# A change to a kernel

A Trainium2 kernel in raw Bass. Each change is traced through the code before it is run; then its result is given, and at the end why.

## The inputs

From the reference program:

~~~python
D_MODEL = 1024
BATCH = 1
SEQ = 256
DEPTH = 2
DEC_BATCH = 8
DEC_SEQ = 1
PAST_LEN = 1024
PAGE_SIZE = 128
N_A_LAYERS = DEPTH // 2
N_B_LAYERS = DEPTH - N_A_LAYERS
RET_HEADS = D_MODEL // 256
RET_DK = D_MODEL // RET_HEADS
RET_DV = 2 * RET_DK
RET_CHUNK = 128
ROPE_BASE = 10000.0
FOX_HEADS = D_MODEL // 64
FOX_HD = 64
Q_BLOCK = 128
N_GROUPS = 4
EXPERTS_PER_GROUP = 8
N_EXPERTS = N_GROUPS * EXPERTS_PER_GROUP
TOP_K_INNER = 2
D_EXPERT = D_MODEL // 4
EPS = 1e-6
NEG_INF = -1e30
kernel_name = 'yoco_retnet_fox_hmoe_step'
~~~

The reference program's inputs, by name, type and shape:

~~~text
x_prompt: float32 [1, 256, 1024]
x_sample: float32 [8, 1, 1024]
c_prompt: float32 [1, 1024]
c_sample: float32 [8, 1024]
state_ret: float32 [1, 8, 4, 256, 512]
cache_k: float32 [80, 128, 16, 64]
cache_v: float32 [80, 128, 16, 64]
cache_logf: float32 [80, 128, 16]
page_table: int32 [8, 8]
w_mod: float32 [2, 1024, 6144]
b_mod: float32 [2, 6144]
g_mix: float32 [2, 1024]
g_ffn: float32 [2, 1024]
w_ret_in: float32 [1, 1024, 6144]
w_ret_out: float32 [1, 2048, 1024]
g_kv: float32 [1024]
w_kvmod: float32 [1024, 2048]
b_kvmod: float32 [2048]
w_kv: float32 [1024, 2048]
w_f: float32 [1024, 16]
b_f: float32 [16]
w_fq: float32 [1, 1024, 1024]
w_fo: float32 [1, 1024, 1024]
w_rg: float32 [2, 1024, 4]
w_re: float32 [2, 1024, 32]
w_e_gate: float32 [2, 1024, 8192]
w_e_up: float32 [2, 1024, 8192]
w_e_down: float32 [2, 8192, 1024]
g_final: float32 [1024]
~~~

## The kernel

This version passes the check below. Parts that the changes do not touch are left out, as marked.

~~~python
from contextlib import ExitStack
import numpy as np
import concourse.bass as bass
from concourse import mybir
F32 = mybir.dt.float32
I32 = mybir.dt.int32
BF16 = mybir.dt.bfloat16
ALU = mybir.AluOpType
ACT = mybir.ActivationFunctionType
AX = mybir.AxisListType.X
ds = bass.ds
P = 128
D = 1024
KT = D // P
TP, NS = 256, 8
T = TP + NS
NC = 1 + NS
RH, RK, RV = 4, 256, 512
# ... lines 19 to 24 left out
NE = NG * EG
# ... lines 26 to 32 left out
PAIRS = NE // 2
ROWS = 64
WR = ROWS - NS
XW = 10
FAR = XW // 2
# ... lines 38 to 40 left out
S_KVM = S_MOE0 + 3 * NE
S_FQ = S_KVM + 8
# ... lines 43 to 54 stand in the diff
PAGES = 8
AT_G = {0: 12, 1: 13, 2: 14, 3: 15}
# ... lines 57 to 72 left out
V_BMOD, V_BKV, V_GAIN, V_BF = 0, 96, 112, 160
N_VEC = 161
G_MIX0, G_MIX1, G_FFN0, G_FFN1, G_KV, G_FINAL = range(6)
SH1, SC1, GT1, SH2, SC2, GT2 = range(6)
# ... lines 77 to 79 left out
        self.at = {}
    def add(self, key, bank):
        self.at[key] = (bank, self.count[bank])
        self.count[bank] += 1
L = [0, 1, 2, 3]
X0, X1, X2, M = 4, 5, 6, 7
def plan_turns():
    t = Turns()
    def mods(g, lo=0, hi=None):
        for i in range(lo, MODS[g][1] if hi is None else hi):
            t.add(("row", g, i), (X1, X2)[(MODS[g][2] + i) % 2])
        if lo == 0:
            t.add(("mod", g), M)
# ... lines 93 to 144 left out
    for i in range(8):
# ... lines 146 to 149 left out
            t.add("sam_norm", X2)
        t.add(("g", i, 1), L[(2 * i + 1) % 4])
# ... lines 152 to 183 stand in the diff
            t.add(("sorted", l, k), k)
        for p in range(PAIRS):
# ... lines 186 to 194 left out
            if p:
                for k in range(4, KT):
                    t.add(("sum", l, p - 1, k), k)
            for i in range(2):
                t.add(("Y", l, p, i), L[2 + i])
# ... lines 200 to 208 stand in the diff
        mods("m1b", i, i + 1)
    t.add("flogit", X1)
# ... lines 211 to 233 left out
    for b in range(NS):
        t.add(("pv", b), (X0, M)[b % 2])
        for hh in range(2):
            t.add(("pT", hh, b), L[2 + hh])
# ... lines 238 to 246 stand in the diff
class Steps:
    def __init__(self, eng, sem):
        self.eng, self.sem, self.n, self.offset = eng, sem, 0, None
    def step(self, ins):
        ins.then_inc(self.sem, 1)
        self.n += 1
    def wait(self):
        self.eng.wait_ge(self.sem, self.n if self.offset is None else self.offset + self.n)
# ... lines 255 to 260 left out
def build(nc, consts, x_in, c_in, vecs, wsmall, wstream, kcache, vcache, lfcache, ptable, state,
          y_out, sp_out, ss_out, k_out, vp_out, vs_out, lf_out):
    at = plan_turns()
    ctx = ExitStack()
    with ctx:
        def sb(name, shape, dt=F32):
            return ctx.enter_context(nc.sbuf_tensor(name, shape, dt))
        def sem(name):
            return ctx.enter_context(nc.semaphore(name))
# ... lines 270 to 276 left out
        xn = sb("xn", [P, KT, T])
        h = sb("h", [P, KT, T])
        ring = sb("ring", [P, R, SW])
        mod = [sb(f"mod{l}", [P, 48, NC]) for l in range(2)]
        kvmod = sb("kvmod", [P, 16, NC])
        coef = sb("coef", [P, KT, NC])
        coef2 = sb("coef2", [P, KT, NC])
        root = sb("root", [P, T])
        rstd = sb("rstd", [P, T])
        ms = sb("ms", [P, KT, NS])
# ... lines 287 to 291 left out
        arena = sb("arena", [P, arena_cols])
# ... lines 293 to 337 left out
        me = Region(0)
        act_g = me.take(FF)
        aff = me.take(FF)
        aff_T = me.take(2, P)
# ... lines 342 to 347 stand in the diff
        gates = me.take(2 * TP)
        match = me.take(2 * TP)
        G = me.take(2, T)
        sg = me.take(PAIRS + FAR)
# ... lines 352 to 360 left out
        first, number = rf[:, 2 * NE:3 * NE], rf[:, 3 * NE:4 * NE]
# ... lines 362 to 364 left out
        place_of = me.take(2, TC)
        key_of = me.take(2, TC)
        more = me.take(NE)
        upto_more = me.take(2, 16 + NE)
# ... lines 369 to 374 stand in the diff
        far_val = me.take(3, XW, rows=1)
        fx = Region(0)
        n2 = fx.take(KT, T)
        fq = fx.take(KT, T)
        fk = fx.take(KT, T)
        fo = n2
# ... lines 381 to 424 left out
        x_loaded = sem("x_loaded")
# ... lines 426 to 431 left out
        state_out = [sem(f"state_out{r}") for r in range(SB)]
# ... lines 433 to 445 left out
        pick_ready = sem("pick_ready")
# ... lines 447 to 455 left out
        far_moved = [sem(f"far_moved{l}") for l in range(2)]
        far_steps = [sem(f"far_steps{l}") for l in range(2)]
        past_ready = sem("past_ready")
        cond_ready = sem("cond_ready")
# ... lines 460 to 466 stand in the diff
        dve_steps = sem("dve_steps")
# ... lines 468 to 483 left out
        p_raw = sem("p_raw")
# ... lines 485 to 490 stand in the diff
        ident, ones = c_("ident"), c_("ones")
        gain = [vec[:, V_GAIN + 8 * g:V_GAIN + 8 * g + 8] for g in range(6)]
# ... lines 493 to 504 left out
        def slot(n, rows=KT):
            return home(n)[0].rearrange("p (k c) -> p k c", k=rows)
        def result(eng, key):
            b, n = at[key]
            eng.wait_ge(filled[b], n + 1)
            return bank[b]
        def free(key):
            return drained[at[key][0]]
        def moved(eng, key):
            b, n = at[key]
            eng.wait_ge(drained[b], n + 1)
# ... lines 516 to 519 left out
        def bc(ap, shape):
            return ap.to_broadcast(shape)
        block = ctx.enter_context(nc.Block())
        @block.sync
        def _(sp):
# ... lines 525 to 533 left out
            def stream(lo, hi):
# ... lines 535 to 540 left out
                for n in range(lo + laps * R, hi):
                    sp.wait_ge(slot_used, n - R + 1)
                    sp.dma_start(ring[:, n % R, :], wstream[n]).then_inc(slot_in[n % R], 16)
            for n in range(R, S_RET + 2):
                sp.wait_ge(slot_used, n - R + 1)
                sp.dma_start(ring[:, n % R, :], wstream[n]).then_inc(slot_in[n % R], 16)
            rest_of_constants()
            stream(S_RET + 2, S_MOE1)
            for n in range(S_MOE1, S_MOE1 + RL):
                if n < S_MOE1 + R:
                    sp.wait_ge(slot_used, n - R + 1)
                elif n == S_MOE1 + R:
                    result(sp, ("pv", NS - 1))
                to, arrived, _ = home(n)
                sp.dma_start(to, wstream[n]).then_inc(arrived, 16)
            laps = 3 * NE // RL - 1
            with sp.Fori(0, laps) as lap:
                for n in range(S_MOE1 + RL, S_MOE1 + 2 * RL):
                    sp.wait_ge(slot_used, lap * RL + (n - RL + 1))
                    to, arrived, _ = home(n)
                    sp.dma_start(to, wstream[ds(lap * RL + n, 1)].rearrange("a p n -> p (a n)")).then_inc(arrived, 16)
            for n in range(S_MOE1 + (laps + 1) * RL, SLOTS):
# ... lines 563 to 568 stand in the diff
            pool.wait_ge(ids_in, 16)
# ... lines 570 to 578 left out
            for p in range(NS * RH // 2):
# ... lines 580 to 583 left out
                for u in (2 * p, 2 * p + 1):
                    pool.dma_start(ss_out[state_of(u)], st(u)).then_inc(state_out[u % SB], 16)
                for u in (2 * p, 2 * p + 1):
                    if u + SB < NS * RH:
                        pool.wait_ge(state_out[u % SB], 16 * (u // SB + 1))
                        pool.dma_start(st(u), state[state_of(u + SB)]).then_inc(state_in[u % SB], 16)
            def page_of(j):
                return pool.value_load(page_ids[0:1, ds(j, 1)], min_val=0, max_val=kcache.shape[0] - 1)
            def load_page(cache, r, page_id):
                pool.dma_start(page[:, r, :], cache[ds(page_id, 1)].rearrange("a p n -> p (a n)")) \
# ... lines 594 to 600 stand in the diff
            def far_weights(l):
# ... lines 602 to 643 left out
            for r in range(SB):
                pool.wait_ge(state_out[r], 16 * len(range(r, NS * RH, SB)))
        @block.tensor
        def _(pe):
            first_of_slot = [False]
            def mm(out, w, rhs, start, stop, done=None):
                ins = nc.tensor.matmul(out, w, rhs, start=start, stop=stop, skip_group_check=True)
                if first_of_slot[0]:
                    ins.then_inc(slot_used, 1)
                    first_of_slot[0] = False
                elif done is not None:
                    ins.then_inc(done, 1)
            def take_slot(n):
                _, arrived, count = home(n)
                pe.wait_ge(arrived, count)
                first_of_slot[0] = n > 0
            def begin(key):
                b, n = at[key]
                if n > 0:
                    pe.wait_ge(drained[b], n)
                return bank[b], filled[b]
            def rms(r):
                ps, full = begin(("rms", r))
# ... lines 667 to 676 stand in the diff
            def mod_turn(g, i):
                moved(pe, ("row", g, i))
                if i == 0:
                    mod_ps[g] = begin(("mod", g))
                ps, full = mod_ps[g]
                for m in range(2):
                    ins = nc.tensor.matmul(ps[:, (2 * i + m) * NC:(2 * i + m + 1) * NC],
                                           mrow[:, (MODS[g][2] + i) % 2, m * P:(m + 1) * P],
                                           c_("fold")[:, 0:NC], start=True, stop=True)
# ... lines 686 to 695 stand in the diff
                        mm(ps[rows, 0:256], cs[:, k, :], w[:, k, :], k < MG, k >= KT - MG,
                           full if k == KT - 1 else None)
                    if i:
                        mod_turn(g, i - 1)
                    if i == n - 1:
                        mod_turn(g, i)
# ... lines 702 to 706 left out
            pe.wait_ge(h_ready, 1)
# ... lines 708 to 807 left out
            def head_output(hd):
# ... lines 809 to 812 left out
                sc = at_sb[:, hd % 2, :]
# ... lines 814 to 857 left out
            for n in range(4):
                outs = []
                for half in range(2):
                    j = S_RO + 2 * n + half
                    pe.wait_ge(o_ready, 4 + 4 * half)
                    take_slot(j)
                    w = slot(j)
                    for m in range(2):
                        if half == 0:
                            outs.append(begin(("rout", n, m)))
                        ps, full = outs[m]
                        for k in range(KT):
# ... lines 870 to 888 stand in the diff
                ps, full = begin(("logitsT", l))
# ... lines 890 to 894 left out
                for c in range(TC):
                    for i in range(2):
                        ps, full = begin(("ht", l, c, i))
                        for k in range(4):
# ... lines 899 to 905 stand in the diff
                ps, full = begin(("count", l))
                for c in range(TC):
                    mm(ps[0:NE, 0:P], chosen[:, 2, c, :], ones, c == 0, c == TC - 1, full if c == TC - 1 else None)
                moved(pe, ("count", l))
                ps, full = begin(("place", l))
                for c in range(TC):
                    out = ps[:, c * NE:(c + 1) * NE]
                    for b in range(c):
                        mm(out, ones, chosen[:, 2, b, :], b == 0, False)
# ... lines 915 to 921 stand in the diff
                for c in range(TC):
# ... lines 923 to 943 left out
                def add_rows(p, ks):
                    if ks[0] == 0:
                        moved(pe, ("Y", l, p, 0))
                        moved(pe, ("Y", l, p, 1))
                        pe.wait_ge(match_ready, PAIRS * l + p + 1)
                    for k in ks:
                        ps, full = begin(("sum", l, p, k))
                        mm(ps[:, 0:T], y_sb[:, k * P:(k + 1) * P], G[:, p % 2, :], True, True, full)
                for p in range(PAIRS):
# ... lines 953 to 975 left out
                    for q in range(2):
# ... lines 977 to 980 left out
                        for i in range(2):
                            ps, full = outs[i]
                            for e in range(2):
                                rows = slice(ROWS * e, ROWS * e + ROWS)
# ... lines 985 to 990 stand in the diff
                    with pe.Fori(0, FAR) as i:
                        pe.wait_ge(far_moved[l], i * 5 + 1)
# ... lines 993 to 1001 left out
                        pe.wait_ge(far_moved[l], i * 5 + 2)
# ... lines 1003 to 1005 left out
                        pe.wait_ge(far_moved[l], i * 5 + 3)
# ... lines 1007 to 1014 left out
                        pe.wait_ge(far_moved[l], i * 5 + 4)
# ... lines 1016 to 1033 stand in the diff
            def strip(s):
                return slice(MW * s, MW * s + MW)
# ... lines 1036 to 1167 left out
            pe.wait_ge(o_rows_ready, 1)
            ps, full = begin("oT")
# ... lines 1170 to 1181 stand in the diff
                if scale is None:
                    return nc.scalar.activation(out, in_, ACT.Copy)
                return nc.scalar.activation(out, in_, ACT.Copy, scale=scale)
            act.wait_ge(cond_in, 16)
            act.wait_ge(cond_zero, 1)
            nc.scalar.activation(cs[:, :, 0:NC], coef[:], ACT.Silu).then_inc(cond_ready, 1)
            eps = c_("eps")
            def mods(g, lo=0, hi=None):
# ... lines 1190 to 1206 stand in the diff
                act.wait_ge(state_in[u % SB], 16 * (u // SB + 1))
                copy(st(u), st(u), GAMMA[u // NS]).then_inc(state_scaled, 1)
            def sample_rows(hd):
                ps = result(act, ("os", hd))
                copy(osb, ps[:]).then_inc(free(("os", hd)), 1)
            def head_square(hd):
# ... lines 1213 to 1215 left out
                nc.scalar.activation(squares, oret[:, 4 * hd:4 * hd + 4, 0:TP], ACT.Square).then_inc(o_squared, 1)
# ... lines 1217 to 1223 left out
            for i in range(8):
                for c in range(2):
                    ps = result(act, ("v", i, c))
                    copy(vtok[:, c, i * 256:(i + 1) * 256], ps[:, 0:256]).then_inc(free(("v", i, c)), 1)
# ... lines 1228 to 1253 left out
            for i in range(8):
# ... lines 1255 to 1263 left out
                if i == 5:
                    root_s = norm_s[:, 0, :, :]
                    moved(act, "sam_norm")
                    nc.scalar.activation(root_s, root_s, ACT.Sqrt, bias=eps, scale=1.0 / RV).then_inc(sam_rooted, 1)
# ... lines 1268 to 1282 stand in the diff
                    for i in range(2):
# ... lines 1284 to 1296 stand in the diff
                nc.scalar.activation(r4[:, 4, :, :], r4[:, 0, :, :], ACT.Exp)
                nc.scalar.activation(r1[:, 7, :], r1[:, 6, :], ACT.Exp).then_inc(route_e, 1)
                for k in range(KT):
                    ps = result(act, ("sorted", l, k))
                    copy(x_sorted[:, k, 0:PICKS], ps[:]).then_inc(free(("sorted", l, k)), 1)
                for p in range(PAIRS):
                    ps = result(act, ("GU", l, p))
                    nc.scalar.activation(act_g, ps[:, 0:FF], ACT.Silu).then_inc(silu_ready, 1)
                    if p == 0:
                        ps = result(act, ("spread", l, 1))
                        copy(gates, ps[:]).then_inc(free(("spread", l, 1)), 1)
                    ps = result(act, ("aT", l, p))
# ... lines 1309 to 1322 stand in the diff
                    copy(fq[:, 2 * i + m, :], ps[:, 0:T], HD ** -0.5).then_inc(free(("fq", i, m)), 1)
# ... lines 1324 to 1327 left out
            nc.scalar.activation(fz[:, 3, :], fz[:, 2, :], ACT.Ln, bias=1.0).then_inc(f_exp, 1)
            for i in range(4):
                for m in range(2):
                    ps = result(act, ("fk", i, m))
                    copy(fk[:, 2 * i + m, :], ps[:, 0:T]).then_inc(free(("fk", i, m)), 1)
# ... lines 1333 to 1336 left out
            act.dma_start(k_out, fk).then_inc(stored, 16)
            for i in range(4):
                for c in range(2):
                    ps = result(act, ("fv", i, c))
                    copy(fv[:, c, i * 256:(i + 1) * 256], ps[:, 0:256]).then_inc(free(("fv", i, c)), 1)
# ... lines 1342 to 1346 left out
            nc.scalar.activation(sum3[:, 2:3], most3[:, 2:3], ACT.Exp, bias=sneg).then_inc(past_exp, 1)
            moved(act, ("fv", 3, 0))
            moved(act, ("fv", 3, 1))
            act.dma_start(vp_out, fv).then_inc(stored, 16)
# ... lines 1351 to 1354 left out
            def head_exp(b):
                for hh in range(2):
# ... lines 1357 to 1359 left out
                    nc.scalar.activation(p_sb[:, hh, P:3 * P], s_sb[:, hh, P:3 * P], ACT.Exp,
                                         bias=hneg[:, hh, 1:2], accum_out=hsum[:, hh, 1:2]).then_inc(p_raw, 1)
            ps = result(act, ("pastT", 0))
            copy(pT_past[:, 0:4, :], ps[:].rearrange("p (g n) -> p g n", g=4)).then_inc(free(("pastT", 0)), 1)
            for b in range(NS):
                head_exp(b)
                for hh in range(2):
                    ps = result(act, ("pT", hh, b))
# ... lines 1368 to 1378 stand in the diff
        def _(dve):
            own_steps = Steps(dve, dve_steps)
            step, wait = own_steps.step, own_steps.wait
            tt, stt, tsc = nc.vector.tensor_tensor, nc.vector.scalar_tensor_tensor, nc.vector.tensor_scalar
# ... lines 1383 to 1385 left out
            def add_bias(g, parts):
                ps = result(dve, ("mod", g))
                at_col = 0
                for out, v0 in parts:
                    tiles = out.shape[1]
                    ins = tt(out, ps[:, at_col:at_col + tiles * NC].rearrange("p (t c) -> p t c", c=NC),
                             bc(vec[:, v0:v0 + tiles].unsqueeze(2), [P, tiles, NC]), ALU.add)
                    at_col += tiles * NC
                ins.then_inc(free(("mod", g)), 1)
                moved(dve, ("mod", g))
            def normalise(r):
                moved(dve, ("rms", r))
# ... lines 1398 to 1406 stand in the diff
                    tsc(out[:, k, 0:TP], xn[:, k, 0:TP], cf[:, k, 0:1], sh[:, k, 0:1], ALU.mult, ALU.add)
                wait()
                tt(out[:, :, TP:T], out[:, :, TP:T], sh[:, :, 1:NC], ALU.add).then_inc(h_ready, 1)
# ... lines 1410 to 1412 left out
            dve.wait_ge(h_ready, 1)
# ... lines 1414 to 1509 left out
            def head_scale(hd):
                tiles = slice(4 * hd, 4 * hd + 4)
# ... lines 1512 to 1516 left out
            def gated(i):
                tiles = slice(2 * i, 2 * i + 2)
# ... lines 1519 to 1559 left out
            def residual(name, gate):
                for n in range(4):
                    for m in range(2):
                        t = 2 * n + m
# ... lines 1564 to 1574 stand in the diff
                wait()
                step(tt(is_max, v, bc(best[0].unsqueeze(2), [P, 3, n]), ALU.is_equal))
# ... lines 1577 to 1580 left out
                wait()
# ... lines 1582 to 1588 stand in the diff
                    dve.wait_ge(sp_stored, 16 * RH)
                else:
                    dve.wait_ge(stored, 32)
                    dve.wait_ge(lf_stored, 16)
                step(nc.vector.memset(lg, 0.0))
# ... lines 1594 to 1602 stand in the diff
                moved(dve, ("logitsT", l))
# ... lines 1604 to 1725 left out
                gate = mod[l][:, 8 * GT2:8 * GT2 + 8, :]
                def add_rows(p):
                    for k in range(KT):
                        ps = result(dve, ("sum", l, p, k))
                        step(tt(ms[:, k, :], ps[:, TP:T], gate[:, k, 1:NC], ALU.mult))
                        stt(x[:, k, 0:TP], ps[:, 0:TP], gate[:, k, 0:1], x[:, k, 0:TP], ALU.mult, ALU.add) \
# ... lines 1732 to 1737 stand in the diff
                for p in range(2):
                    take_windows(p)
                for p in range(PAIRS):
                    ps = result(dve, ("GU", l, p))
                    dve.wait_ge(silu_ready, PAIRS * l + p + 1)
# ... lines 1743 to 1745 left out
                    if p == 0:
# ... lines 1747 to 1749 left out
                        nc.vector.tensor_copy(sg[:, 0:PAIRS], ps[:, 0:PAIRS]).then_inc(free(("sample_gates", l)), 1)
# ... lines 1751 to 1753 left out
                    else:
                        add_rows(p - 1)
# ... lines 1756 to 1765 stand in the diff
                        for e in range(2):
# ... lines 1767 to 1771 left out
                        tt(aff, bank[0][:, FF:2 * FF], act_g, ALU.mult).then_inc(far_moved[l], 1)
                        dve.wait_ge(far_product[l], i * 5 + 3)
                        nc.vector.tensor_copy(aff_T, bank[1][:, 0:2 * P].rearrange("p (m n) -> p m n", m=2)) \
                            .then_inc(far_moved[l], 1)
# ... lines 1776 to 1778 left out
                        ins.then_inc(far_moved[l], 1)
# ... lines 1780 to 1785 left out
                        tt(x[:, :, TP:T], x[:, :, TP:T], ms[:], ALU.add).then_inc(far_moved[l], 1)
# ... lines 1787 to 1802 stand in the diff
            step(nc.vector.memset(qa, 0.0))
            moved(dve, ("fq", 3, 0))
            moved(dve, ("fq", 3, 1))
# ... lines 1806 to 1819 left out
            tsc(fz[:, 0, :], ps[0:FH, 0:T], vec[0:FH, V_BF:V_BF + 1], None, ALU.add).then_inc(free("flogit"), 1)
            moved(dve, "flogit")
            stt(fz[:, 1, :], fz[:, 0, :], -1.0, fz[:, 0, :], ALU.mult, ALU.min).then_inc(f_neg, 1)
            dve.wait_ge(f_exp, 2)
            stt(fz[:, 1, :], fz[:, 0, :], 0.0, fz[:, 3, :], ALU.min, ALU.subtract).then_inc(logf_ready, 1)
# ... lines 1825 to 1938 left out
            residual("fout", mod[1][:, 8 * GT1:8 * GT1 + 8, :])
            dve.wait_ge(stored, 32)
# ... lines 1941 to 1949 stand in the diff
        a, n = CONST[name]
# ... lines 1951 to 1984 left out
    pair = np.arange(PAIRS + FAR)
    put("rowkey", np.where(row[:, None] < WR, WR * (2 * pair[None, :] + i[:, None] // ROWS) + row[:, None], -1))
    put("mask", row[:, None] == WR + np.arange(NS)[None, :])
    for half in range(2):
# ... lines 1989 to 1998 left out
def column_slots(w):
    return w.reshape(KT, P, -1, 256).transpose(2, 1, 0, 3).reshape(-1, P, SW)
def weight_stream(w_mod, w_kvmod, w_ret_in, w_ret_out, w_kv, w_fq, w_fo, w_gate, w_up, w_down):
    s = np.empty((SLOTS, P, SW), np.float32)
    m0, m1, kvm = column_slots(w_mod[0]), column_slots(w_mod[1]), column_slots(w_kvmod)
    s[S_M0A:S_M0A + 8] = m0[0:8]
    s[S_M0B:S_M0B + 4] = m0[8:12]
    s[S_RET:S_RET + 24] = column_slots(w_ret_in)
    s[S_M0C:S_M0C + 8] = m0[12:20]
    s[S_RO:S_RO + 8] = w_ret_out.reshape(2, KT, P, 4, 256).transpose(3, 0, 2, 1, 4).reshape(8, P, SW)
# ... lines 2009 to 2018 stand in the diff
        m[:, 0:4] = gu.transpose(3, 0, 2, 1, 4, 5, 6).reshape(PAIRS, 4, P, SW)
        m[:, 4:6] = w_down[l].reshape(PAIRS, 2, 2, P, D).transpose(0, 2, 3, 1, 4).reshape(PAIRS, 2, P, SW)
    return s
def kernel(x_prompt, x_sample, c_prompt, c_sample, state_ret, cache_k, cache_v, cache_logf, page_table,
# ... lines 2023 to 2038 left out
    ins = {
        "consts": constants(),
        "x_in": features(np.concatenate([a["x_prompt"][0], a["x_sample"][:, 0]])),
        "c_in": features(np.concatenate([a["c_prompt"], a["c_sample"]])),
        "vecs": vectors,
        "wsmall": np.concatenate(small, 1),
# ... lines 2045 to 2072 left out
    sp = r["sp_out"].transpose(0, 2, 1, 3).reshape(1, 1, RH, RK, RV)
    ss = r["ss_out"].transpose(0, 2, 1, 3).reshape(1, NS, RH, RK, RV)
    return (y[None, :TP], y[TP:, None], sp, ss, k[None, :TP], vp, lf[None, :TP], k[TP:, None], vs, lf[TP:, None])
~~~

## The check

Each version is built for the chip and then run in the instruction-level simulator with its race detector on. The run must end, and the outputs must be finite and agree with the reference within bounds. A version can fail by a data race, a semaphore race, a deadlock, NaN or inf, wrong values, a read of memory that it has not written, or a refusal by the build. The simulator fills memory that was never written with NaN and refuses most reads of bytes that still belong to an earlier tile.

## Change 1, to the kernel above

~~~diff
--- before.py
+++ after.py
@@ -43,12 +43,17 @@
 S_M1B = S_FQ + 1
 S_KV = S_FQ + 8
 S_FO = S_KV + 8
-S_M1C = S_FO + 4
-S_M1D = S_M1C + 8
+S_M1C = S_FO + 1
+S_M1D = S_FO + 12
 S_MOE1 = S_M1D + 4
 SLOTS = S_MOE1 + 3 * NE
 MODS = {"m0a": (S_M0A, 8, 0, 1), "m0b": (S_M0B, 4, 8, 1), "m0c": (S_M0C, 8, 12, 1), "m0d": (S_M0D, 12, 20, 1),
         "kvm": (S_KVM, 8, 32, 1), "m1b": (S_M1B, 4, 40, 2), "m1c": (S_M1C, 8, 44, 1), "m1d": (S_M1D, 4, 52, 1)}
+def mod_slot(g, i):
+    first, _, _, apart = MODS[g]
+    if g == "m1c":
+        return first + (3 * (i // 2) + i % 2 if i < 4 else i + 3)
+    return first + apart * i
 SB = 8
 AT_V = {3: 0, 4: 1, 5: 2, 6: 3, 7: 4}
 AT_HEAD = {0: (5, 6), 1: (7, 8), 2: (9, 10), 3: (11,)}
@@ -152,32 +157,28 @@
         if i in AT_G:
             rows(AT_G[i])
     mods("m0c")
+    t.add(("rms", 1), X0)
     for n in range(4):
         for m in range(2):
             t.add(("rout", n, m), L[(2 * n + m) % 4])
     def moe(l):
         if l == 0:
-            mods("m0d", 0, 2)
+            mods("m0d", 0, 5)
         else:
-            mods("m1c", 0, 3)
-        t.add(("rms", 1 + 2 * l), X0)
-        if l == 0:
-            mods("m0d", 2, 8)
-        else:
-            mods("m1c", 3)
+            mods("m1c", 4)
         t.add(("logits", l), X1)
         t.add(("logitsT", l), X1)
         for c in range(TC):
             for i in range(2):
                 t.add(("ht", l, c, i), L[2 * c + i])
         if l == 0:
-            mods("m0d", 8, 10)
+            mods("m0d", 5, 9)
         else:
             mods("m1d", 0, 2)
         t.add(("count", l), X2)
         t.add(("place", l), X0)
         if l == 0:
-            mods("m0d", 10)
+            mods("m0d", 9)
         else:
             mods("m1d", 2)
         for k in range(KT):
@@ -200,9 +201,8 @@
         for k in range(KT):
             t.add(("sum", l, PAIRS - 1, k), 4 + k % 4)
     moe(0)
-    mods("kvm", 0, 2)
     t.add(("rms", 2), X0)
-    mods("kvm", 2)
+    mods("kvm")
     for i in range(4):
         for m in range(2):
             t.add(("fq", i, m), L[(2 * i + m) % 4])
@@ -238,9 +238,12 @@
         t.add(("po", b), L[0])
         if b + 1 < NS:
             head_scores(b + 1)
+    t.add(("rms", 3), X0)
     for n in range(4):
         for m in range(2):
             t.add(("fout", n, m), L[(2 * n + m) % 4])
+        if n < 2:
+            mods("m1c", 2 * n, 2 * n + 2)
     moe(1)
     t.add(("rms", 4), X0)
     return t.at
@@ -342,6 +345,7 @@
         xw = me.take(2, KT, 2 * ROWS)
         x_sorted = me.take(KT, PICKS + WR)
         y_sb = me.take(D)
+        sq_at = me.at
         h_tok = me.take(TC, D)
         pick = me.take(TC, PICKS)
         keys = me.take(2 * TP)
@@ -369,6 +373,7 @@
         before_more = me.take(NE)
         far_base = me.take(NE)
         count_T = me.take(P, rows=NE)
+        sq_last = arena[:, sq_at:sq_at + KT * T].rearrange("p (k n) -> p k n", k=KT)
         sample_w = me.take(2, NE, rows=NS)
         far_of = me.take(2, XW, NE, rows=1)
         far_part = me.take(3, XW * NE, rows=1).rearrange("p r (j e) -> p r j e", j=XW)
@@ -460,7 +465,11 @@
         cond_zero = sem("cond_zero")
         squared = sem("squared")
         h_ready = sem("h_ready")
-        x_ready = sem("x_ready")
+        x_pair = sem("x_pair")
+        sq_pair = sem("sq_pair")
+        xn_tile = sem("xn_tile")
+        h_tile = sem("h_tile")
+        far_squared = [sem(f"far_squared{l}") for l in range(2)]
         o_squared = sem("o_squared")
         o_rooted = sem("o_rooted")
         o_ready = sem("o_ready")
@@ -485,6 +494,7 @@
         p_ready = sem("p_ready")
         sp_stored = sem("sp_stored")
         stored = sem("stored")
+        y_stored = sem("y_stored")
         def c_(name, rows=P):
             a, n = CONST[name]
             return cst[0:rows, a:a + n]
@@ -563,6 +573,10 @@
                 sp.wait_ge(slot_used, n - RL + 1)
                 to, arrived, _ = home(n)
                 sp.dma_start(to, wstream[n]).then_inc(arrived, 16)
+            for i in range(KT // 2):
+                sp.wait_ge(h_tile, 3 * KT + 2 * i + 2)
+                sp.dma_start(y_out[:, 2 * i:2 * i + 2, :], h[:, 2 * i:2 * i + 2, :]).then_inc(y_stored, 16)
+            sp.wait_ge(y_stored, 16 * (KT // 2))
         @block.gpsimd
         def _(pool):
             pool.dma_start(page_ids[:], ptable).then_inc(ids_in, 16)
@@ -594,7 +608,7 @@
                     .then_inc(page_in[r], 16)
             for r in range(SB):
                 pool.wait_ge(state_out[r], 16 * len(range(r, NS * RH, SB)))
-            pool.wait_ge(x_ready, 1)
+            pool.wait_ge(pick_ready, 1)
             pool.wait_ge(sp_stored, 16 * RH)
             for r in range(PAGES):
                 load_page(kcache, r, page_of(r))
@@ -667,10 +681,20 @@
                 pe.wait_ge(squared, r + 1)
                 for k in range(KT):
                     mm(ps[:, 0:T], ones, xn[:, k, :], k == 0, k == KT - 1, full if k == KT - 1 else None)
-            def columns(key, n, m, src):
+            rms_ps = {}
+            def rms_pair(r, i, sq):
+                if i == 0:
+                    rms_ps[r] = begin(("rms", r))
+                ps, full = rms_ps[r]
+                pe.wait_ge(sq_pair, 4 * (r - 1) + i + 1)
+                for k in (2 * i, 2 * i + 1):
+                    mm(ps[:, 0:T], ones, sq[:, k, :], k == 0, k == KT - 1, full if k == KT - 1 else None)
+            def columns(key, n, m, src, tiles=None):
                 w = slot(n)
                 ps, full = begin(key)
                 for k in range(KT):
+                    if tiles is not None:
+                        pe.wait_ge(h_tile, tiles + k + 1)
                     mm(ps[:, 0:T], w[:, k, m * P:(m + 1) * P], src[:, k, :], k == 0, k == KT - 1,
                        full if k == KT - 1 else None)
             mod_ps = {}
@@ -686,10 +710,10 @@
                 if i == MODS[g][1] - 1:
                     ins.then_inc(full, 1)
             def mods(g, lo=0, hi=None):
-                first, n, _, apart = MODS[g]
+                n = MODS[g][1]
                 for i in range(lo, n if hi is None else hi):
-                    take_slot(first + apart * i)
-                    w = slot(first + apart * i)
+                    take_slot(mod_slot(g, i))
+                    w = slot(mod_slot(g, i))
                     ps, full = begin(("row", g, i))
                     for k in range(KT):
                         rows = slice(k % MG * MW, k % MG * MW + MW)
@@ -870,19 +894,21 @@
                             mm(ps[:, 0:T], w[:, k, m * P:(m + 1) * P], oret[:, half * KT + k, :],
                                half == 0 and k == 0, half == 1 and k == KT - 1,
                                full if half == 1 and k == KT - 1 else None)
+                    if half == 0 and n:
+                        rms_pair(1, n - 1, xn)
             def moe(l, base):
                 if l == 0:
                     mods("m0d", 0, 2)
                 else:
-                    mods("m1c", 0, 3)
-                rms(1 + 2 * l)
+                    mods("m1c", 4, 6)
+                rms_pair(1 + 2 * l, 3, xn)
                 if l == 0:
-                    mods("m0d", 2, 8)
+                    mods("m0d", 2, 5)
                 else:
-                    mods("m1c", 3)
-                pe.wait_ge(h_ready, 2 + 3 * l)
+                    mods("m1c", 6)
                 ps, full = begin(("logits", l))
                 for k in range(KT):
+                    pe.wait_ge(h_tile, 2 * KT * l + k + 1)
                     mm(ps[0:36, 0:T], w_r[l][:, k, :], h[:, k, :], k == 0, k == KT - 1,
                        full if k == KT - 1 else None)
                 moved(pe, ("logits", l))
@@ -899,7 +925,7 @@
                             ins = nc.tensor.transpose(ps[:, k * P:(k + 1) * P], h[:, 4 * i + k, c * P:(c + 1) * P], ident)
                         ins.then_inc(full, 1)
                 if l == 0:
-                    mods("m0d", 8, 10)
+                    mods("m0d", 5, 9)
                 else:
                     mods("m1d", 0, 2)
                 pe.wait_ge(chosen_ready, l + 1)
@@ -915,7 +941,7 @@
                     mm(out, c_("upto")[:, 0:P], chosen[:, 2, c, :], c == 0, True)
                 mm(ps[:, 2 * NE:4 * NE], count_T, c_("before", NE), True, True, full)
                 if l == 0:
-                    mods("m0d", 10)
+                    mods("m0d", 9)
                 else:
                     mods("m1d", 2)
                 pe.wait_ge(pick_ready, l + 1)
@@ -985,6 +1011,8 @@
                                 mm(ps[rows, :], aff_T[:, q, rows], w[:, e, i * 512:(i + 1) * 512], q == 0, q == 1,
                                    full if q * e else None)
                 add_rows(PAIRS - 1, range(KT))
+                for i in range(3):
+                    rms_pair(2 + 2 * l, i, sq_last)
                 with pe.If(further(pe, l) > 0):
                     for k in range(4, KT):
                         moved(pe, ("sum", l, PAIRS - 1, k))
@@ -1016,18 +1044,19 @@
                         for k in range(KT):
                             mm(bank[k][:, 0:T], y_sb[:, k * P:(k + 1) * P], G[:, 0, :], True, True,
                                far_product[l] if k == KT - 1 else None)
-                    pe.wait_ge(far_moved[l], 5 * FAR)
+                    pe.wait_ge(far_squared[l], 1)
+                    for k in range(6):
+                        mm(rms_ps[2 + 2 * l][0][:, 0:T], ones, sq_last[:, k, :], k == 0, False)
             moe(0, S_MOE0)
             mods("kvm", 0, 2)
-            rms(2)
+            rms_pair(2, 3, sq_last)
             mods("kvm", 2)
-            pe.wait_ge(h_ready, 3)
             for i in range(4):
                 take_slot(S_FQ + 2 * i)
                 for m in range(2):
-                    columns(("fq", i, m), S_FQ + 2 * i, m, h)
+                    columns(("fq", i, m), S_FQ + 2 * i, m, h, KT if i + m == 0 else None)
                 mods("m1b", i, i + 1)
-            pe.wait_ge(h_ready, 4)
+            pe.wait_ge(h_ready, 2)
             ps, full = begin("flogit")
             for k in range(KT):
                 mm(ps[0:FH, 0:T], w_f[:, k, :], n2[:, k, :], k == 0, k == KT - 1, full if k == KT - 1 else None)
@@ -1170,12 +1199,17 @@
             mm(ps[:, 0:P], o_rows.rearrange("p u d -> p (u d)"), ident, True, True, full)
             moved(pe, "oT")
             moved(pe, ("po", NS - 1))
+            fo_at = (0, 3, 6, 7)
             for n in range(4):
-                take_slot(S_FO + n)
+                take_slot(S_FO + fo_at[n])
                 for m in range(2):
-                    columns(("fout", n, m), S_FO + n, m, fo)
+                    columns(("fout", n, m), S_FO + fo_at[n], m, fo)
+                    if n and m == 0:
+                        rms_pair(3, n - 1, xn)
+                if n < 2:
+                    mods("m1c", 2 * n, 2 * n + 2)
             moe(1, S_MOE1)
-            rms(4)
+            rms_pair(4, 3, sq_last)
         @block.scalar
         def _(act):
             def copy(out, in_, scale=None):
@@ -1190,17 +1224,23 @@
                 for i in range(lo, MODS[g][1] if hi is None else hi):
                     ps = result(act, ("row", g, i))
                     copy(mrow[:, (MODS[g][2] + i) % 2, :], ps[:, 0:256]).then_inc(free(("row", g, i)), 1)
-            def rms(r):
-                if r == 0:
-                    act.wait_ge(x_loaded, 16)
-                else:
-                    act.wait_ge(x_ready, r)
-                nc.scalar.activation(xn[:], x[:], ACT.Square).then_inc(squared, 1)
+            def square_pair(r, i, sq):
+                act.wait_ge(x_pair, 4 * (r - 1) + i + 1)
+                pair = slice(2 * i, 2 * i + 2)
+                nc.scalar.activation(sq[:, pair, :], x[:, pair, :], ACT.Square).then_inc(sq_pair, 1)
+            def rms_root(r):
                 ps = result(act, ("rms", r))
                 nc.scalar.activation(root[:], ps[:, 0:T], ACT.Sqrt, bias=eps, scale=1.0 / D) \
                     .then_inc(free(("rms", r)), 1)
+            def prompt_tiles(r, cf, sh):
+                for k in range(KT):
+                    act.wait_ge(xn_tile, KT * (r - 1) + k + 1)
+                    nc.scalar.activation(h[:, k, 0:TP], xn[:, k, 0:TP], ACT.Identity, bias=sh[:, k, 0:1],
+                                         scale=cf[:, k, 0:1]).then_inc(h_tile, 1)
             act.wait_ge(consts_in, 32)
-            rms(0)
+            act.wait_ge(x_loaded, 16)
+            nc.scalar.activation(xn[:], x[:], ACT.Square).then_inc(squared, 1)
+            rms_root(0)
             mods("m0a")
             mods("m0b")
             def scale_state(u):
@@ -1268,15 +1308,23 @@
             mods("m0c")
             def moe(l):
                 if l == 0:
+                    act.wait_ge(state_out[SB - 1], 16 * len(range(SB - 1, NS * RH, SB)))
+                    for i in range(3):
+                        square_pair(1, i, xn)
                     mods("m0d", 0, 2)
-                    act.wait_ge(state_out[SB - 1], 16 * len(range(SB - 1, NS * RH, SB)))
                 else:
-                    mods("m1c", 0, 3)
-                rms(1 + 2 * l)
+                    square_pair(3, 0, xn)
+                    mods("m1c", 2, 4)
+                    square_pair(3, 1, xn)
+                    square_pair(3, 2, xn)
+                    mods("m1c", 4, 6)
+                square_pair(1 + 2 * l, 3, xn)
+                rms_root(1 + 2 * l)
                 if l == 0:
-                    mods("m0d", 2, 8)
+                    mods("m0d", 2, 5)
                 else:
-                    mods("m1c", 3)
+                    mods("m1c", 6)
+                prompt_tiles(1 + 2 * l, coef, mod[l][:, 8 * SH2:8 * SH2 + 8, :])
                 ps = result(act, ("logits", l))
                 copy(lgT, ps[0:36, 0:T]).then_inc(free(("logits", l)), 1)
                 for c in range(TC):
@@ -1284,13 +1332,13 @@
                         ps = result(act, ("ht", l, c, i))
                         copy(h_tok[:, c, i * 512:(i + 1) * 512], ps[:]).then_inc(free(("ht", l, c, i)), 1)
                 if l == 0:
-                    mods("m0d", 8, 10)
+                    mods("m0d", 5, 9)
                 else:
                     mods("m1d", 0, 2)
                 ps = result(act, ("count", l))
                 copy(count_T, ps[0:NE, 0:P]).then_inc(free(("count", l)), 1)
                 if l == 0:
-                    mods("m0d", 10)
+                    mods("m0d", 9)
                 else:
                     mods("m1d", 2)
                 act.wait_ge(route_x, l + 1)
@@ -1309,14 +1357,21 @@
                     copy(aff_T, ps[:, 0:2 * P].rearrange("p (m n) -> p m n", m=2)).then_inc(free(("aT", l, p)), 1)
                     ps = result(act, ("Y", l, p, 0))
                     copy(y_sb[:, 0:512], ps[:]).then_inc(free(("Y", l, p, 0)), 1)
+                for i in range(3):
+                    square_pair(2 + 2 * l, i, sq_last)
                 with act.If(further(act, l) > 0):
                     with act.Fori(0, FAR) as i:
                         act.wait_ge(far_product[l], i * 5 + 2)
                         nc.scalar.activation(act_g, bank[0][:, 0:FF], ACT.Silu).then_inc(far_silu[l], 1)
+                    act.wait_ge(far_moved[l], 5 * FAR)
+                    nc.scalar.activation(sq_last[:, 0:6, :], x[:, 0:6, :], ACT.Square).then_inc(far_squared[l], 1)
             moe(0)
+            square_pair(2, 3, sq_last)
             mods("kvm", 0, 2)
-            rms(2)
-            mods("kvm", 2)
+            rms_root(2)
+            mods("kvm", 2, 5)
+            prompt_tiles(2, coef2, mod[1][:, 8 * SH1:8 * SH1 + 8, :])
+            mods("kvm", 5)
             for i in range(4):
                 for m in range(2):
                     ps = result(act, ("fq", i, m))
@@ -1368,11 +1423,14 @@
                     copy(pT_sb[:, hh, :], ps[:, 0:3 * P]).then_inc(free(("pT", hh, b)), 1)
                 ps = result(act, ("po", b))
                 copy(fo[:, b, 0:TP], ps[:, 0:TP]).then_inc(free(("po", b)), 1)
+            mods("m1c", 0, 2)
             moe(1)
-            rms(4)
-            act.wait_ge(h_ready, 6)
-            act.dma_start(y_out, h[:]).then_inc(stored, 16)
-            act.wait_ge(stored, 16 * 3)
+            square_pair(4, 3, sq_last)
+            rms_root(4)
+            for k in range(KT):
+                act.wait_ge(xn_tile, 3 * KT + k + 1)
+                copy(h[:, k, :], xn[:, k, :], gain[G_FINAL][:, k:k + 1]).then_inc(h_tile, 1)
+            act.wait_ge(stored, 16 * 2)
             act.wait_ge(lf_stored, 16)
             act.wait_ge(vs_stored, 16)
         @block.vector
@@ -1398,9 +1456,23 @@
                 step(nc.vector.reciprocal(rstd[:], root[:]))
                 wait()
                 step(tt(xn[:], x[:], bc(rstd[:].unsqueeze(1), [P, KT, T]), ALU.mult))
+            def scaling(cf, g, table, scale):
+                step(stt(cf[:], table[:, 8 * scale:8 * scale + 8, :], 1.0, bc(gain[g].unsqueeze(2), [P, KT, NC]),
+                         ALU.add, ALU.mult))
+            def normalise_tiles(r, cf, sh):
+                moved(dve, ("rms", r))
+                step(nc.vector.reciprocal(rstd[:], root[:]))
+                wait()
+                step(tt(xn[:, :, TP:T], x[:, :, TP:T], bc(rstd[:, TP:T].unsqueeze(1), [P, KT, NS]), ALU.mult))
+                wait()
+                step(tt(h[:, :, TP:T], xn[:, :, TP:T], cf[:, :, 1:NC], ALU.mult))
+                wait()
+                step(tt(h[:, :, TP:T], h[:, :, TP:T], sh[:, :, 1:NC], ALU.add))
+                for k in range(KT):
+                    tt(xn[:, k, 0:TP], x[:, k, 0:TP], rstd[:, 0:TP], ALU.mult).then_inc(xn_tile, 1)
             def modulate(out, cf, g, table, shift, scale):
-                sh, sc = table[:, 8 * shift:8 * shift + 8, :], table[:, 8 * scale:8 * scale + 8, :]
-                step(stt(cf[:], sc, 1.0, bc(gain[g].unsqueeze(2), [P, KT, NC]), ALU.add, ALU.mult))
+                sh = table[:, 8 * shift:8 * shift + 8, :]
+                scaling(cf, g, table, scale)
                 wait()
                 step(tt(out[:, :, TP:T], xn[:, :, TP:T], cf[:, :, 1:NC], ALU.mult))
                 for k in range(KT):
@@ -1564,11 +1636,13 @@
                         ps = result(dve, (name, n, m))
                         stt(x[:, t, 0:TP], ps[:, 0:TP], gate[:, t, 0:1], x[:, t, 0:TP], ALU.mult, ALU.add)
                         tt(ms[:, t, :], ps[:, TP:T], gate[:, t, 1:NC], ALU.mult).then_inc(free((name, n, m)), 1)
-                moved(dve, (name, 3, 0))
-                moved(dve, (name, 3, 1))
-                tt(x[:, :, TP:T], x[:, :, TP:T], ms[:], ALU.add).then_inc(x_ready, 1)
+                    moved(dve, (name, n, 0))
+                    moved(dve, (name, n, 1))
+                    pair = slice(2 * n, 2 * n + 2)
+                    tt(x[:, pair, TP:T], x[:, pair, TP:T], ms[:, pair, :], ALU.add).then_inc(x_pair, 1)
+            add_bias("m0c", [(mod[0][:, 24:40, :], V_BMOD + 24)])
+            scaling(coef, G_FFN0, mod[0], SC2)
             residual("rout", mod[0][:, 8 * GT1:8 * GT1 + 8, :])
-            add_bias("m0c", [(mod[0][:, 24:40, :], V_BMOD + 24)])
             def first_max(v, most, is_max, weight, first, best):
                 n = v.shape[2]
                 step(nc.vector.tensor_reduce(best[0], v, AX, ALU.max))
@@ -1582,7 +1656,10 @@
                 step(tt(most, weight, bc(best[1].unsqueeze(2), [P, 3, n]), ALU.is_equal))
                 wait()
             def moe(l):
-                normalise(1 + 2 * l)
+                if l == 1:
+                    add_bias("m1c", [(mod[1][:, 24:40, :], V_BMOD + 72)])
+                    scaling(coef, G_FFN1, mod[1], SC2)
+                normalise_tiles(1 + 2 * l, coef, mod[l][:, 8 * SH2:8 * SH2 + 8, :])
                 if l == 0:
                     for r in range(SB):
                         dve.wait_ge(state_out[r], 16 * len(range(r, NS * RH, SB)))
@@ -1594,9 +1671,7 @@
                 step(nc.vector.memset(x_sorted[:, :, PICKS:], 0.0))
                 step(nc.vector.memset(upto_more[:, :, 0:16], 0.0))
                 step(nc.vector.memset(sg[:, PAIRS:], 0.0))
-                if l == 1:
-                    add_bias("m1c", [(mod[1][:, 24:40, :], V_BMOD + 72)])
-                modulate(h, coef, G_FFN0 + l, mod[l], SH2, SC2)
+                wait()
                 ps = result(dve, ("logitsT", l))
                 nc.vector.tensor_copy(lg[:, 0:2, :], ps[:, 0:72].rearrange("p (c n) -> p c n", c=2))
                 nc.vector.tensor_copy(lg[0:NS, 2, :], ps[0:NS, 72:108]).then_inc(free(("logitsT", l)), 1)
@@ -1732,6 +1807,20 @@
                             .then_inc(free(("sum", l, p, k)), 1)
                     wait()
                     step(tt(x[:, :, TP:T], x[:, :, TP:T], ms[:], ALU.add))
+                def add_last_rows(p):
+                    for k in range(KT):
+                        ps = result(dve, ("sum", l, p, k))
+                        step(tt(ms[:, k, :], ps[:, TP:T], gate[:, k, 1:NC], ALU.mult))
+                        stt(x[:, k, 0:TP], ps[:, 0:TP], gate[:, k, 0:1], x[:, k, 0:TP], ALU.mult, ALU.add) \
+                            .then_inc(free(("sum", l, p, k)), 1)
+                        if k % 2:
+                            pair = slice(k - 1, k + 1)
+                            wait()
+                            ins = tt(x[:, pair, TP:T], x[:, pair, TP:T], ms[:, pair, :], ALU.add)
+                            if k < KT - 1:
+                                ins.then_inc(x_pair, 1)
+                            else:
+                                step(ins)
                 wait()
                 for k in range(KT):
                     moved(dve, ("sorted", l, k))
@@ -1756,10 +1845,11 @@
                     match_rows(p % 2, c_("rowkey")[:, p:p + 1], sg[:, p:p + 1], own_steps, match_ready)
                     ps = result(dve, ("Y", l, p, 1))
                     nc.vector.tensor_copy(y_sb[:, 512:D], ps[:]).then_inc(free(("Y", l, p, 1)), 1)
-                add_rows(PAIRS - 1)
+                add_last_rows(PAIRS - 1)
                 with dve.If(further(dve, l) > 0):
                     for k in range(4, KT):
                         moved(dve, ("sum", l, PAIRS - 1, k))
+                    dve.wait_ge(sq_pair, 4 * (1 + 2 * l) + 3)
                     far_own = Steps(dve, far_steps[l])
                     with dve.Fori(0, FAR) as i:
                         far_own.enter(i, 2 + KT + 1)
@@ -1787,16 +1877,17 @@
                         far_own.leave(FAR)
                     dve.wait_ge(far_moved[l], 5 * FAR)
                 wait()
-                tsc(ms[:, 0, 0:1], ms[:, 0, 0:1], 0.0, None, ALU.mult).then_inc(x_ready, 1)
+                tsc(ms[:, 0, 0:1], ms[:, 0, 0:1], 0.0, None, ALU.mult).then_inc(x_pair, 1)
             moe(0)
-            normalise(2)
+            scaling(coef2, G_MIX1, mod[1], SC1)
+            normalise_tiles(2, coef2, mod[1][:, 8 * SH1:8 * SH1 + 8, :])
             step(nc.vector.memset(n2s, 0.0))
             step(nc.vector.memset(lf_rep, 0.0))
             step(nc.vector.tensor_copy(only_bf, c_("negeye")))
-            modulate(h, coef2, G_MIX1, mod[1], SH1, SC1)
             add_bias("kvm", [(kvmod[:], V_BKV)])
+            dve.wait_ge(xn_tile, 2 * KT)
             modulate(n2, coef, G_KV, kvmod, 0, 1)
-            dve.wait_ge(h_ready, 4)
+            dve.wait_ge(h_ready, 2)
             nc.vector.tensor_copy(n2s[:, :, 0:NS], n2[:, :, TP:T]).then_inc(n2s_ready, 1)
             half = [slice(64 * r, 64 * r + 64) for r in range(2)]
             step(nc.vector.memset(qz_cols, 0.0))
@@ -1941,9 +2032,11 @@
             dve.wait_ge(vs_stored, 16)
             dve.wait_ge(lf_stored, 16)
             moe(1)
-            normalise(4)
+            moved(dve, ("rms", 4))
+            step(nc.vector.reciprocal(rstd[:], root[:]))
             wait()
-            tt(h[:], xn[:], bc(gain[G_FINAL].unsqueeze(2), [P, KT, T]), ALU.mult).then_inc(h_ready, 1)
+            for k in range(KT):
+                tt(xn[:, k, :], x[:, k, :], rstd[:], ALU.mult).then_inc(xn_tile, 1)
 def constants():
     c = np.zeros((P, N_CONST), np.float32)
     def put(name, value):
@@ -2009,10 +2102,10 @@
     s[S_M0D:S_M0D + 12] = np.concatenate([m0[20:24], m1[0:8]])
     s[S_KVM:S_KVM + 8] = kvm
     s[S_FQ:S_FQ + 8] = np.stack([column_slots(w_fq), m1[8:12]], 1).reshape(8, P, SW)
-    s[S_M1C:S_M1C + 8] = m1[12:20]
+    s[[mod_slot("m1c", i) for i in range(8)]] = m1[12:20]
     s[S_M1D:S_M1D + 4] = m1[20:24]
     s[S_KV:S_KV + 8] = column_slots(w_kv)
-    s[S_FO:S_FO + 4] = column_slots(w_fo)
+    s[[S_FO, S_FO + 3, S_FO + 6, S_FO + 7]] = column_slots(w_fo)
     for l, base in ((0, S_MOE0), (1, S_MOE1)):
         m = s[base:base + 3 * NE].reshape(PAIRS, 6, P, SW)
         gu = np.stack([w[l].reshape(4, 2, P, PAIRS, 2, FF) for w in (w_gate, w_up)], 5)
~~~

### Trace

1. The diff, hunk by hunk.
- Slot map: m1c is interleaved with w_fo over S_FO..S_FO+11, and `mod_slot` is added.
- `plan_turns`: rms 1 and rms 3 are placed before rout and fout, rms 2 before kvm, and the m0d/m1c splits change.
- Arena: `sq_last` is 8*264 = 2112 columns at `sq_at`, over `h_tok` and what follows it.
- Semaphores: `x_ready` becomes `x_pair`. New ones are `sq_pair`, `xn_tile`, `h_tile`, `far_squared` and `y_stored`.
- SP stores y in four pieces. Pool waits on `pick_ready`.
- PE: `rms_pair`, tile waits, a redo after the far loop.
- ScalarE: `square_pair`, `rms_root`, `prompt_tiles`, a moved `state_out[SB - 1]` wait, final scaling.
- VectorE: `scaling`, `normalise_tiles`, `add_last_rows`, moved `add_bias` calls.
- Host: stream indices.

2. Does the stream order match PE? `mod_slot("m1c", i)` gives S_FO+1, +2, +4, +5, +8, +9, +10, +11. w_fo is at +0, +3, +6, +7. PE takes 0; 1,2; 3; 4,5; 6; 7; then 8..11. That is ascending, so the `slot_used` arithmetic holds. S_M1D = S_FO+12 as before. The host writes the same indices. In rout and fout, `rms_pair` comes after a column matmul of the slot, so it never takes the `first_of_slot` increment.

3. Do bank turns agree? For m0d the plan is 0-4, logits, 5-8, count, 9-11. PE and ScalarE both use 0-1, 2-4, 5-8, 9-11. Base 20 is even, so row 4 uses X1 before logits, and row 5 uses X2. For m1c: 0-1, 2-3, then 4-7 before logits. On X0, rms 1 is begun at rout n=1 and rms 3 at fout n=1, and the interleaved rows use X1/X2 and their folds M. An open rms group therefore shares its bank with no other `start=True`. Bank order matches.

4. Counts of `x_pair`. rout gives 4. `add_last_rows` gives 3 (k=1,3,5) and the closing `tsc` the fourth: 8. fout reaches 12, layer 1 reaches 16. `square_pair(r, i)` waits for 4(r-1)+i+1: 1..4, 5..8, 9..12, 13..16. `xn_tile` and `h_tile` reach 8, 16, 24, 32. Logits wait for 16l+k+1, fq for 8+k+1, SP for 24+2i+2. `h_ready` now gets 1 from the first modulate and 2 from n2, and the visible waits are 1 and 2. Counts match.

5. Can rout deadlock? PE at n=1 waits `sq_pair` 1, which needs `x_pair` 1. VectorE reaches it after `add_bias("m0c")`, whose matmuls PE issued before rout. ScalarE has copied the m0c rows and waits only on a state store issued by Pool. At n=3, `sq_pair` 3 needs rout n=2, already issued. No cycle.

6. fout: ScalarE does rows 0-1, square 0, rows 2-3, squares 1-2, rows 4-5, square 3, root, rows 6-7. PE does n=0, rows 0-1, n=1 m=0, pair 0, rows 2-3, n=2 with pair 1, n=3 with pair 2, rows 4-5, pair 3, rows 6-7. VectorE's `add_bias("m1c")` comes after all `x_pair` increments. Every wait is met.

7. kvm: ScalarE squares pair 3, copies rows 0-1, does the root, copies rows 2-4, then `prompt_tiles(2)`. That needs VectorE, which needs `moved(dve, ("rms", 2))`, given by the root. `coef2` is separate from the `coef` that G_KV overwrites. `dve.wait_ge(xn_tile, 2 * KT)` closes VectorE's own read after write.

8. The far loop: PE holds pairs 0-2 of rms 2 in bank 4, and the far loop writes `bank[k]` for all 8 banks. Is the sum lost? ScalarE waits `far_moved` 5*FAR, squares x[0:6] again and increments `far_squared`. PE then redoes k=0..5 with `start` at k=0, and pair 3 follows outside the If. VectorE changes x only after `sq_pair` 4(1+2l)+3, that is 7 or 15, exactly the three early squares. This also orders its earlier x writes through k=5.

9. `sq_last` over the moe region: `h_tok` takes TC*1024. The four ht banks suggest TC=2, so 2048 columns and 64 of `pick`. ScalarE writes there after it has copied every sorted result, so PE's sort reads are done. VectorE's later memsets of attention buffers follow the rms 2 drain, after PE's last `sq_last` read. Whether left-out far lines read `pick` is not shown.

10. xn: squares of rout pair 0 overwrite xn earlier than before. `x_pair` 1 requires rout n=0 with both halves, so `o_ready` is 8 and the gating is done. The `state_out[SB - 1]` wait was moved ahead of these writes. In `normalise_tiles`, VectorE overwrites xn after the rms drain, so PE has read all squares.

11. Moved release: `normalise_tiles(1)` raises `xn_tile` before VectorE waits for the other `state_out[r]` and `sp_stored`. ScalarE can then write h, `lgT` and `h_tok` without those waits, where `h_ready` used to come after them. Do state slots or the sp_out source share bytes with `h_tok` or `lgT`? A store still in flight would race there. Of the `state_out[r]` semaphores, ScalarE waits only for slot 7's. The lines placing `st`, the prompt state and `lgT` are left out, so an overlap is not shown. For layer 1, VectorE waits `stored`, `vs_stored` and `lf_stored` before `moe(1)`, hence before its release.

12. Sample columns: VectorE writes h[:, :, TP:T] with waits between dependent steps, and the prompt tiles' `xn_tile` increments come later on its strict FIFO queue. `prompt_tiles` writes only 0:TP. The added `wait()` replaces the one that modulate gave the memsets.

13. Legality: Identity with [P,1] scale and bias, and Copy with a [P,1] scale, are SBUF operands of the kind that the Trainium skill's ScalarE page allows. The y pieces share `y_stored`, and only the full 64 is waited for. Pool's `pick_ready` depends on nothing that Pool gives later.

14. Weighing: counts, banks and slots agree, and the far redo repairs the overwritten bank. The riskiest new access is `h_tok`/`lgT` in layer 0 ahead of the store waits (step 11). It would be a data race if the hidden layout overlaps the source of a store still in flight, and no printed line shows that it does. The riskiest access that can be traced is bank 4 across the far loop, closed by `pe.wait_ge(far_squared[l], 1)` with the k==0 restart. The forecast is a pass, with a data race as the main alternative.

Verdict before the run: it passes the check (chance of passing: 62 in 100).

### Result

The version passed the check.

## Why change 1 passed

A near version failed with a data race:

~~~text
RaceCondition: Single-core race (core 0)
WRITE(arena) without proper synchronization with prior op WRITE(arena) which is DVE instruction #271, but this WRITE is only synchronized with DVE instructions through #270.
Prior Instruction I-9027 : DVE Memset wait:S[sp_stored]>=64 out=[dt.float32@arena_set+13541:[[25600, 128], [1, 108]]] mode=Const constant=0  update:S[dve_steps]++1
Current Instruction I-9032 : DVE TensorCopy wait:S[filled5]>=23 out=[dt.float32@arena_set+13541:[[25600, 128], [1, 72]]] in=[dt.float32@bank5_set:[[512, 128], [1, 72]]] 
~~~

From that version to this one:

~~~diff
--- before.py
+++ after.py
@@ -1672,4 +1672,5 @@
                 step(nc.vector.memset(upto_more[:, :, 0:16], 0.0))
                 step(nc.vector.memset(sg[:, PAIRS:], 0.0))
+                wait()
                 ps = result(dve, ("logitsT", l))
                 nc.vector.tensor_copy(lg[:, 0:2, :], ps[:, 0:72].rearrange("p (c n) -> p c n", c=2))
~~~

The near version broke at the reuse of `lg` in `moe(l)`. `step(nc.vector.memset(lg, 0.0))` clears it, and `nc.vector.tensor_copy(lg[:, 0:2, :], ...)` then overwrites part of it. Before the change, `modulate(h, ...)` stood between them, and the `wait()` inside it covered the memsets. The change takes that call out: `scaling` and `normalise_tiles` run ahead of the memsets, and ScalarE's `prompt_tiles` does the prompt columns, so the memsets' cover had to be written out. The added `wait()` before `result(dve, ("logitsT", l))` does that: it waits for every counted VectorE step.

The near version lacks only that line. Its message names DVE #271, I-9027, a memset of 108 columns at arena+13541. It also names I-9032, a copy of 72 columns at the same address. These are `lg` (3 × 36) and `lg[:, 0:2, :]` (2 × 36). The copy was ordered only through #270. Its one wait is `filled5` >= 23, the `logitsT` result. That chain likely runs back only to the `xn_tile` writes just before the memset.

The deciding rule comes from the message: issue order on VectorE does not order two writes of the same bytes. The skill page measures stale same-engine reads after writes, not two writes, so harm on a chip is not run.

Bank 4 is rewritten by the far loop. PE's redo after `pe.wait_ge(far_squared[l], 1)` covers that.

The trace in hindsight. The forecast was right. Step 12 reached the deciding line, "The added `wait()` replaces the one that modulate gave the memsets", but did not name the overlapping `lg` pair or rank it as the risk. Step 3 is false in "shares its bank with no other `start=True`": the far loop runs `mm(bank[k][:, 0:T], ..., True, True, ...)` for all 8 k, bank 4 included, while rms 2 + 2l is open. Step 8 found this and closed it. The other counts hold: `x_pair` 4, 8, 12, 16; far waits 7 and 15; `y_stored` 64. Steps 9 and 11 rest on left-out layout and far lines. The pass settles, for the simulated run only, step 11's doubt about stores in flight; whether the far loop was entered is not shown.

To carry over. When a helper call that contains a step wait is moved or removed, list the earlier writes on that engine which its wait covered. Check that each still has a wait before the same bytes are written or read again.
